# A change to a kernel

A Trainium2 kernel in raw Bass. Each change is traced through the code before it is run; then its result is given, and at the end why.

## The inputs

From the reference program:

~~~python
D_MODEL = 1024
BATCH = 1
SEQ = 256
DEPTH = 1
N_META = 16
NORM_EPS = 1e-6
DA_HEADS = 8
DA_HEAD_DIM = 64
DA_V_DIM = 2 * DA_HEAD_DIM
DA_QK = DA_HEADS * 2 * DA_HEAD_DIM
DA_V = DA_HEADS * DA_V_DIM
Q_BLOCK = 128
ALIBI_SLOPES = tuple(2.0 ** (-8.0 * (h + 1) / DA_HEADS) for h in range(DA_HEADS))
DN_HEADS = 8
DN_HEAD_DIM = 128
DN_QK = DN_HEADS * DN_HEAD_DIM
DN_V = DN_HEADS * DN_HEAD_DIM
DN_CONV = 4
DN_CHUNK = 64
N_GROUPS = 4
EXPERTS_PER_GROUP = 8
N_EXPERTS = N_GROUPS * EXPERTS_PER_GROUP
D_EXPERT = 256
TOP_K = 2
IN_SIZES = (DA_QK, DA_QK, DA_V, DN_QK, DN_QK, DN_V, DN_V, DN_HEADS, DN_HEADS, D_MODEL, D_MODEL)
IN_OFFSETS = tuple(int(s) for s in np.cumsum(IN_SIZES)[:-1])
W_IN_COLS = int(sum(IN_SIZES))
kernel_name = "hybrid_diffattn_gdn_hmoe_block"
F32 = jnp.float32
~~~

The reference program's inputs, by name, type and shape:

~~~text
x: float32 [1, 256, 1024]
meta_tokens: float32 [16, 1024]
norm1_w: float32 [1, 1024]
w_in: float32 [1, 1024, 9232]
lambda_q1: float32 [1, 64]
lambda_k1: float32 [1, 64]
lambda_q2: float32 [1, 64]
lambda_k2: float32 [1, 64]
da_subln_w: float32 [1, 128]
dn_conv_w: float32 [1, 4, 3072]
dn_A_log: float32 [1, 8]
dn_dt_bias: float32 [1, 8]
dn_norm_w: float32 [1, 128]
w_branch_attn: float32 [1, 1024, 1024]
w_branch_dn: float32 [1, 1024, 1024]
w_out: float32 [1, 1024, 1024]
norm2_w: float32 [1, 1024]
router_group_w: float32 [1, 1024, 4]
router_group_b: float32 [1, 4]
router_expert_w: float32 [1, 1024, 32]
router_expert_b: float32 [1, 32]
expert_w_gate: float32 [1, 32, 1024, 256]
expert_w_up: float32 [1, 32, 1024, 256]
expert_w_down: float32 [1, 32, 256, 1024]
final_norm_w: float32 [1024]
~~~

## The kernel

This version passes the check below. Parts that the changes do not touch are left out, as marked.

~~~python
from contextlib import ExitStack
import math
import concourse.bass as bass
from concourse import mybir
P = 128
D = 1024
NC = D // P
Q = P // 2
META = 16
SEQ = 256
L = META + SEQ
TT = SEQ // P
H = 8
# ... lines 14 to 18 left out
N_GROUPS, PER_GROUP, N_EXPERTS, D_EXPERT = 4, 8, 32, 256
EPB = 4
N_BATCH = N_EXPERTS // EPB
CAP = P // EPB
UNIT = 2048
SLOTS = 12
TWINS = (0, 1, 2, 3, 4, 5, 8, 9)
# ... lines 26 to 44 left out
def hybrid_block(nc, x, meta_tokens, norm1_w, w_in, lambda_q1, lambda_k1, lambda_q2, lambda_k2, da_subln_w,
                 dn_conv_w, dn_A_log, dn_dt_bias, dn_norm_w, w_branch_attn, w_branch_dn, w_out, norm2_w,
                 router_group_w, router_group_b, router_expert_w, router_expert_b, expert_w_gate,
                 expert_w_up, expert_w_down, final_norm_w, out, dbg=None):
    with ExitStack() as ctx:
        def sem(name):
            return ctx.enter_context(nc.semaphore(name))
# ... lines 52 to 54 left out
        bank = [ctx.enter_context(nc.psum_tensor(f"bank{i}", [P, 512], F32)) for i in range(8)]
        top = [0]
        def at(start, *shape):
            n = math.prod(shape)
            ap = arena[:, start:start + n]
            if len(shape) == 2:
                return ap.rearrange("p (a b) -> p a b", b=shape[1])
            if len(shape) == 3:
                return ap.rearrange("p (a b c) -> p a b c", b=shape[1], c=shape[2])
            return ap
# ... lines 65 to 67 left out
        def new(*shape):
# ... lines 69 to 71 left out
            return at(start, *shape)
        ring = new(SLOTS, UNIT)
        w_hi = [rounded(f"w_hi{i}", (TSLOTS + i) * UNIT, NC, P) for i in range(NSPLIT)]
        w_lo = [rounded(f"w_lo{i}", (TSLOTS + i) * UNIT + D, NC, P) for i in range(NSPLIT)]
        spare = (TSLOTS + NSPLIT) * UNIT
        gx, gs = at(spare, 2, SEQ), at(spare + 2 * SEQ, 2, SEQ)
        S = at(spare + 4 * SEQ, H, P)
# ... lines 79 to 91 left out
        ssq, rstd = new(4), new(4)
        NCOL = 2 * H + 1
        blog, alog, dtb, eA, beta, g, sp, tmp17 = (new(NCOL) for _ in range(8))
# ... lines 95 to 106 left out
        yaT_start = top[0]
# ... lines 108 to 111 left out
        v_meta = at(spare, H, P)
        NPREP = 3
        dist, bias = new(TT, L), new(NPREP, L)
        prob = at(dv_start, 2, 2, L)
        wT = new(2, 3, P)
        vtmp = new(2, L)
        osq = at(dv_start + H * P + 6 * P, SEQ)
        rs_rows = at(FLOATS - FLOATS % 8 - L, L)
# ... lines 120 to 125 left out
        xin = at(dqk_start, 3, D)
        vec_rows = at(dqk_start + 3 * D, P)
        w_ba = at(dqk_start + 3 * D + P, NC, 16)
# ... lines 129 to 136 left out
        gbT = at(yaT_start, H, SEQ)
        mixT = gaT
        um = at(zone + 8 * 512, H, P)
        h_tok = at(uT_start, TT, D)
        u2_start = uT_start + 2 * UNIT + UNIT + 288
        u2T = at(u2_start, NC, SEQ)
        u2, u2T_all = at(u2_start, TT, D), at(dqk_start, NC, SEQ)
        top[0] = zone + UNIT
        r_w = at(uT_start + TT * D, NC, 36)
        down_twin = [at(u2_start + TT * D, UNIT), at(uT_start, UNIT)]
        r_b, norm2_pc = at(u2_start + TT * D + UNIT, 36), at(u2_start + TT * D + UNIT + 36, NC)
# ... lines 148 to 152 left out
        sc = new(12, TT)
        pick, pickw = new(TT, EPB, CAP), new(TT, EPB, CAP)
        pickT = new(TT, P)
        xg = new(NC, P)
        sil, hid, hidT = new(D_EXPERT), new(D_EXPERT), new(2, P)
        dsb = new(D)
        junk = dsb
        fnorm_b = new(D)
        ovcnt = new(2)
        ovi = new(1).bitcast(I32)
        ftmp = new(SEQ)
# ... lines 164 to 170 stand in the diff
        h_in, norms_in, stored = sem("h_in"), sem("norms_in"), sem("stored")
        slot_in = [sem(f"slot_in{i}") for i in range(SLOTS)]
        twin_in = {i: sem(f"twin_in{i}") for i in TWINS}
        ident_ready, const_ready = sem("ident_ready"), sem("const_ready")
        vec_T, vec_ready = sem("vec_T"), sem("vec_ready")
        ssq_ready, var_ready, rstd_ready, xn_ready = sem("ssq_ready"), sem("var_ready"), sem("rstd_ready"), sem("xn_ready")
        xT_ready, uT_ready = sem("xT_ready"), sem("uT_ready")
        ba_ready, ba_meta_ready, ba_spread, ba_logits = sem("ba_ready"), sem("ba_meta_ready"), sem("ba_spread"), sem("ba_logits")
        g_exp, g_ready, gc_ready, gc_copied, gate_cols = sem("g_exp"), sem("g_ready"), sem("gc_ready"), sem("gc_copied"), sem("gate_cols")
        cols_dve, lam_dot, lam_exp = sem("cols_dve"), sem("lam_dot"), sem("lam_exp")
        tile_ready, tile_copied, mixed = sem("tile_ready"), sem("tile_copied"), sem("mixed")
        tr_ready, tr_copied = sem("tr_ready"), sem("tr_copied")
        bias_ready, scores_ready, biased, nmax_ready, exp_ready, w_ready = (sem("bias_ready"), sem("scores_ready"), sem("biased"), sem("nmax_ready"), sem("exp_ready"), sem("w_ready"))
        o_ready, osq_ready, oss_ready = sem("o_ready"), sem("osq_ready"), sem("oss_ready")
        conv_ready, csig, silu_ready, csq_ready, css_ready, rs_ready, qk_ready, spread_ready, o_copied = (sem("conv_ready"), sem("csig"), sem("silu_ready"), sem("csq_ready"), sem("css_ready"), sem("rs_ready"), sem("qk_ready"), sem("spread_ready"), sem("o_copied"))
        gate_ready = sem("gate_ready")
        w_hi_ready, w_lo_ready, u_hi, u_lo = sem("w_hi_ready"), sem("w_lo_ready"), sem("u_hi"), sem("u_lo")
        yd_hi_ready, yd_lo_ready = sem("yd_hi_ready"), sem("yd_lo_ready")
        dn_pe = [sem("dn_pe_a"), sem("dn_pe_b")]
        dn_dve = [sem("dn_dve_a"), sem("dn_dve_b")]
        dn_act = [sem("dn_act_a"), sem("dn_act_b")]
        dn_pool = [sem("dn_pool_a"), sem("dn_pool_b")]
        dec_masked = [sem("dec_masked_a"), sem("dec_masked_b")]
        dve_step, act_step, pool_step = sem("dve_step"), sem("act_step"), sem("pool_step")
        ssq2_ready, var2_ready, rstd2_ready, u2_ready, hT_ps, hT_ready = (
            sem(n) for n in ("ssq2_ready", "var2_ready", "rstd2_ready", "u2_ready", "hT_ps", "hT_ready"))
        lgT_ps, lgT_ready, f_u2T_ps, f_u2T = sem("lgT_ps"), sem("lgT_ready"), sem("f_u2T_ps"), sem("f_u2T")
        logits_ready, r_exp_in, r_exp, assigned, ranked, routed = (sem("logits_ready"), sem("r_exp_in"), sem("r_exp"), sem("assigned"), sem("ranked"), sem("routed"))
        rank_ready, comb_ready, ovf_ready, ov_sum, ov_flag = sem("rank_ready"), sem("comb_ready"), sem("ovf_ready"), sem("ov_sum"), sem("ov_flag")
        picked, gathered, xg_a, xg_d, g_sig, hid_ready, hidT_ps, hidT_ready, down_a, down_d, combined = (
            sem(n) for n in ("picked", "gathered", "xg_a", "xg_d", "g_sig", "hid_ready", "hidT_ps", "hidT_ready",
                             "down_a", "down_d", "combined"))
# ... lines 203 to 214 stand in the diff
            return ring[:, u % TSLOTS, :].rearrange("p (c n) -> p c n", c=NC)
        def wait_split(eng, q):
            eng.wait_ge(w_hi_ready, q + 1)
            eng.wait_ge(w_lo_ready, q + 1)
        def split_source(eng, q):
            n = SPLIT[q]
            u, half = divmod(n, 2)
            eng.wait_ge(slot_in[u % TSLOTS], 16 * (u // TSLOTS + 1))
            if q >= NSPLIT:
                eng.wait_ge(tile_ready, SPLIT[q - NSPLIT] + 1)
            return unit(u)[:, :, half * P:(half + 1) * P]
        def split_high(q):
            nc.scalar.activation(w_hi[q % NSPLIT], split_source(nc.scalar, q), ACT.Copy).then_inc(w_hi_ready, 1)
# ... lines 228 to 238 left out
        def pair_of(e, odd):
            return gate_up_twin[e] if odd and 2 * e in TWINS else ring[:, 2 * e:2 * e + 2, :]
        def gate_up(e, odd):
            return pair_of(e, odd).rearrange("p m (c f) -> p c m f", c=NC)
        def down_in(e, odd):
            return down_twin[e] if odd and NC + e in TWINS else ring[:, NC + e, :]
        def down_of(e, odd):
            return down_in(e, odd).rearrange("p (c n) -> p c n", c=2)
        TOKENS = [slice(META + t * P, META + (t + 1) * P) for t in range(TT)] + [slice(0, META)]
# ... lines 248 to 285 left out
        def small(c, i, half):
            return work[c][i].rearrange("p h (a e) -> p a (h e)", a=1)[:, 0, half * 4 * Q:(half + 1) * 4 * Q].rearrange("p (h e) -> p h e", e=Q)
# ... lines 288 to 299 left out
        def done(engine, key, before=False):
# ... lines 301 to 303 left out
        def wait_step(eng, engine, key, before=False):
# ... lines 305 to 308 left out
        every, first_half, rest = slice(None), slice(0, H // 2), slice(H // 2, H)
        RESULTS = [[(every, every, slice(0, SEQ - P)), (every, first_half, slice(SEQ - P, SEQ))],
                   [(every, rest, slice(SEQ - P, SEQ))]]
        AFTER = 4
        filler = list(range(FIRST["dq"] + SLOTS_A, FIRST["yd"] - AFTER))
        after = list(range(FIRST["yd"] - AFTER, FIRST["yd"]))
# ... lines 315 to 319 left out
        for i, group in enumerate(groups):
            while given < 2 * len(filler) and given * (len(groups) - 4) < i * 2 * len(filler):
                MIX_ORDER.append(("half", (filler[given // 2], given % 2)))
# ... lines 323 to 326 left out
        MIX_ORDER += [("half", (filler[k // 2], k % 2)) for k in range(given, 2 * len(filler))]
        BEHIND = []
        held = []
        for what in MIX_ORDER:
            if what[0] == "half":
                n, half = what[1]
                if half == 0:
# ... lines 334 to 343 left out
        for i, n in enumerate(after):
            MIX_ORDER.append(("tile", n))
            BEHIND += [("split", n)] + ([("result", i)] if i < 2 else []) + [("tile", n)]
        block = ctx.enter_context(nc.Block())
        @block.sync
        def _(sp):
# ... lines 350 to 352 left out
            for u in range(N_UNITS):
# ... lines 354 to 363 left out
                sp.dma_start(unit(u), src[:, :, c0:c0 + 2 * P]).then_inc(slot_in[u % TSLOTS], 16)
# ... lines 365 to 374 left out
            def load_unit(first_expert, odd, s):
                signal = (twin_in if odd and s in TWINS else slot_in)[s]
                if s < NC:
                    e, m = divmod(s, 2)
                    src = (w_gate_e, w_up_e)[m]
                    dst = pair_of(e, odd)[:, m, :]
                else:
                    e = s - NC
                    src, dst = w_down_r, down_in(e, odd)
                sp.dma_start(dst, src[:, bass.ds(first_expert + e, 1), :].rearrange("p a x -> p (a x)")).then_inc(signal, 16)
# ... lines 385 to 399 left out
            for s in (0, 1, 4, 5):
                load_unit(EPB, True, s)
            for i, s in enumerate(out_slots):
                wait_tiles(s)
                load_unit(0, False, s)
                if i == 1:
                    load_unit(EPB, True, NC)
            sp.wait_ge(tile_ready, len(TILES))
            for s in (2, 3):
                load_unit(EPB, True, s)
            sp.wait_ge(gathered, 1)
            sp.wait_ge(u2_ready, TT)
            load_unit(EPB, True, NC + 1)
            def load_shared(first_expert, odd, slots):
                for s in slots:
                    if s not in TWINS:
                        load_unit(first_expert, odd, s)
            def load_twins(first_expert, odd, slots):
# ... lines 418 to 433 stand in the diff
            with sp.Fori(0, N_BATCH // 2 - 2) as pair:
                load_batch((2 * pair + 2) * EPB, False, 2 * pair + 1)
                load_batch((2 * pair + 3) * EPB, True, 2 * pair + 2)
            load_batch((N_BATCH - 2) * EPB, False, N_BATCH - 3)
            load_batch((N_BATCH - 1) * EPB, True, N_BATCH - 2, last=True)
            sp.wait_ge(ov_flag, 1)
            beyond = sp.value_load(ovi[0:1, 0:1], min_val=0, max_val=2 * SEQ)
            with sp.If(beyond > 0):
                with sp.Fori(0, N_EXPERTS) as e:
                    sp.wait_ge(combined, N_BATCH)
                    sp.wait_ge(f_y, e * 4 + 1)
                    sp.dma_start(ring[:, 0, :], w_gate_e[:, bass.ds(e, 1), :].rearrange("p a x -> p (a x)")).then_inc(f_in, 16)
                    sp.dma_start(ring[:, 1, :], w_up_e[:, bass.ds(e, 1), :].rearrange("p a x -> p (a x)")).then_inc(f_in, 16)
# ... lines 447 to 452 stand in the diff
        def _(pool):
            n_step = [0]
            def link(ins):
                n_step[0] += 1
# ... lines 457 to 482 left out
            for q in range(2):
                rows, cols = slice(q * Q, (q + 1) * Q), slice(q * Q, (q + 1) * Q)
                pool.tensor_copy(ident_c[rows, :], ident[rows, cols])
                link(pool.tensor_copy(block16_c[rows, :], block16[rows, cols]))
                link(pool.memset(off32_c[rows, :], 0.0))
                for b in range(2):
                    half = slice(q * Q + 32 * b, q * Q + 32 * b + 32)
                    link(pool.memset(off32_c[half, 32 * b:32 * b + 32], 1.0))
# ... lines 491 to 526 left out
            def dn(t, c, s):
# ... lines 528 to 531 left out
                hs = slice(4 * c, 4 * c + 4)
# ... lines 533 to 553 left out
        def _(pe):
# ... lines 555 to 573 left out
            def tile(n, chunks=range(NC)):
                kind, j = TILES[n]
                u, half = divmod(n, 2)
# ... lines 577 to 579 left out
                if chunks[0] == 0:
                    if n in SPLIT:
                        wait_split(pe, q)
                    else:
                        pe.wait_ge(slot_in[u % TSLOTS], 16 * (u // TSLOTS + 1))
# ... lines 585 to 638 left out
            for n in range(FIRST["aq"], FIRST["dq"]):
# ... lines 640 to 643 left out
                if n == FIRST["aq"] + 1:
                    pe.wait_ge(g_ready, 1)
                    real, own = slice(0, 2 * H), slice(2 * H, NCOL)
# ... lines 647 to 649 left out
                    pe.matmul(bank[5][:, 33:34], block16, g[:, own], start=True, stop=True).then_inc(gc_ready, 1)
            def att_scores(i):
# ... lines 652 to 656 left out
                for m in range(2):
                    half = slice(64 * m, 64 * m + 64)
# ... lines 659 to 721 left out
            def dn(t, c, s):
# ... lines 723 to 740 left out
                else:
                    cols = slice(META + t * P, META + (t + 1) * P)
# ... lines 743 to 801 left out
                elif s == "m":
                    for half in range(2):
                        last = pe.matmul(bank[2 + half][:, :], w[7][:, 0, :], um[:, 4 * half:4 * half + 4, :],
# ... lines 805 to 818 left out
            for what, arg in MIX_ORDER:
                if what == "tile":
                    tile(arg)
                elif what == "half":
# ... lines 823 to 849 left out
            def piece_seed(t, i):
                return pe.matmul(bank[2 * t + i // 2][:, (i % 2) * 256:(i % 2 + 1) * 256], ident,
                                 h_tok[:, t, i * 256:(i + 1) * 256], start=(i % 2 == 0), stop=False, skip_group_check=True)
# ... lines 853 to 876 left out
            def wait_weights(pair, odd, s):
                before = 16 * (N_UNITS // TSLOTS) if s < TSLOTS else 0
                if s not in TWINS:
                    pe.wait_ge(slot_in[s], (2 * pair + odd) * 16 + before + 16)
                elif odd:
# ... lines 882 to 888 stand in the diff
                    for c in range(4 * group, 4 * group + 4):
                        for t in range(TT):
                            last = pe.matmul(bank[6 + group][:, (c % 4) * P:(c % 4 + 1) * P], u2[:, t, c * P:(c + 1) * P],
                                             pick[:, t].rearrange("p e s -> p (e s)"), start=(t == 0), stop=(t == TT - 1))
                    last.then_inc(gathered, 1)
                    if first and group == 0:
# ... lines 895 to 897 left out
                for m, used in enumerate((gate_used, up_used)):
                    for s in range(m, NC, 2):
                        wait_weights(pair, odd, s)
                    for c in range(NC):
                        if m == 0 and c == 4:
                            pe.wait_ge(xg_d, b + 1)
                        for e in range(EPB):
                            last = pe.matmul(bank[4 + 2 * m][CAP * e:CAP * (e + 1), 0:D_EXPERT],
                                             xg[:, c, CAP * e:CAP * (e + 1)], gate_up(e, odd)[:, c, m],
                                             start=(c == 0), stop=(c == NC - 1), tile_position=(0, CAP * e))
                    last.then_inc(used, 1)
# ... lines 909 to 914 left out
                for fc in range(2):
                    last = pe.transpose(bank[5][:, (2 + fc) * P:(3 + fc) * P], hid.rearrange("p (q c) -> p c q", c=2)[:, fc], ident)
                last.then_inc(hidT_ps, 1)
                pe.wait_ge(hidT_ready, b + 1)
# ... lines 919 to 930 stand in the diff
                        last = pe.matmul(bank[2 * t + half][:, :], pickT[:, t, :], dsb[:, half * 512:(half + 1) * 512],
                                         start=False, stop=False, skip_group_check=True)
# ... lines 933 to 941 stand in the diff
                    pe.sem_inc(s, 1)
                for t in range(TT):
                    for c in range(NC):
                        last = pe.transpose(bank[4 + 2 * t + c // 4][:, (c % 4) * P:(c % 4 + 1) * P],
# ... lines 946 to 948 left out
                with pe.Fori(0, N_EXPERTS) as e:
# ... lines 950 to 958 left out
                    for t in range(TT):
                        for half in range(2):
                            k = 2 * t + half
                            for fc in range(2):
                                last = pe.matmul(bank[5][:, :], fhT[:, fc, t * P:(t + 1) * P], f_down[:, fc, half * 512:(half + 1) * 512],
# ... lines 964 to 966 left out
                            last = pe.matmul(bank[k][:, :], ident, dsb[:, 0:512], start=False, stop=False, skip_group_check=True)
                            last.then_inc(f_sum, 1)
        @block.scalar
        def _(act):
# ... lines 971 to 982 left out
            squares = at(zone, 3, D)
            for t in range(4):
                if t < 3:
                    rows = P if t < TT else META
                    act.activation(squares[0:rows, t, :], xin[0:rows, t, :], ACT.Square, accum_out=ssq[0:rows, t:t + 1]).then_inc(ssq_ready, 1)
                if t:
                    rows = P if t - 1 < TT else META
                    act.wait_ge(var_ready, t)
                    link(act.activation(rstd[0:rows, t - 1:t], ssq[0:rows, t - 1:t], ACT.Ln))
                    act.activation(rstd[0:rows, t - 1:t], rstd[0:rows, t - 1:t], ACT.Exp, scale=-0.5).then_inc(rstd_ready, 1)
            def decay_logs():
                act.wait_ge(ba_logits, 1)
                act.wait_ge(const_ready, 1)
                act.activation(beta, blog, ACT.Exp, scale=-1.0)
                act.activation(eA, eA, ACT.Exp)
                link(act.activation(sp, tmp17, ACT.Exp, scale=-1.0))
# ... lines 999 to 1004 left out
            def tile_out(n):
# ... lines 1006 to 1010 left out
                if kind == "ak":
                    if j == 0:
                        act.wait_ge(uT_ready, 3)
                    last = act.activation(akT[:, j, :], ps[:, 0:L], ACT.Copy)
                elif kind == "av":
                    if j >= 2:
                        act.wait_ge(tr_ready, j - 1)
                    last = act.activation(vtmp[:, j % 2, :], ps[:, 0:L], ACT.Copy)
                elif kind == "aq":
                    last = act.activation(aqT[:, j, :], ps[:, 0:SEQ], ACT.Copy)
                elif kind in ("dq", "dk", "dv"):
# ... lines 1022 to 1024 left out
                    act.activation(cbuf[:, c % 2, CONV - 1:], ps[:, 0:L], ACT.Copy)
# ... lines 1026 to 1029 left out
                    last = act.activation(acc[:, c % NACC, :], ps[:, 0:L], ACT.Copy, scale=tap(CONV - 1, c))
                else:
# ... lines 1032 to 1034 left out
                    if kind == "gate":
                        act.activation(gx[:, k % 2, :], ps[:, 0:SEQ], ACT.Copy, scale=0.5)
                    last = act.activation(gs[:, k % 2, :], ps[:, 0:SEQ], ACT.Tanh, scale=0.5)
                last.then_inc(tile_copied, 1)
            def tr_out(key):
# ... lines 1040 to 1042 left out
                if kind == "v":
                    act.activation(v_meta[0:META, i, :], ps[0:META, 0, :], ACT.Copy)
                    last = act.activation(v_tok[:, :, i, :], ps[:, 1:3, :], ACT.Copy)
                elif kind == "dv":
                    last = act.activation(dv_tok[:, :, i, :], ps[:, 1:3, :], ACT.Copy)
                else:
# ... lines 1049 to 1051 left out
                    act.activation(wT[0:META, i % 2, 0, :], ps[0:META, 0, :], ACT.Copy)
                    last = act.activation(wT[:, i % 2, 1:2 + t, :], ps[:, 1:2 + t, :], ACT.Copy)
# ... lines 1054 to 1057 left out
            for t in range(3):
                act.wait_ge(uT_ready, t + 1)
                act.activation(uT_hi[:, :, TOKENS[t]], uT[:, :, TOKENS[t]], ACT.Copy).then_inc(u_hi, 1)
# ... lines 1061 to 1081 left out
            def att_sq(h):
# ... lines 1083 to 1086 left out
                act.activation(osq, bank[5 + h % 2][:, 0:SEQ], ACT.Square).then_inc(osq_ready, 1)
# ... lines 1088 to 1092 left out
            def conv_sq(c):
# ... lines 1094 to 1096 left out
                act.activation(csq[:, c % 2, :], (dqT if c < H else dkT)[:, c % H, :], ACT.Square).then_inc(csq_ready, 1)
            def roots():
# ... lines 1099 to 1102 left out
                act.activation(rs_rows[0:NSS, :], rs_rows[0:NSS, :], ACT.Exp, scale=-0.5, bias=c_rs[0:NSS, :]).then_inc(rs_ready, 1)
            for m in range(SLOTS_A):
# ... lines 1105 to 1109 left out
                if 18 <= m < 26:
                    act.wait_ge(silu_ready, m - 2 + 1)
                    act.activation(dvT_meta[:, m - 18, :], acc[:, (m - 2) % NACC, 0:META], ACT.Copy)
# ... lines 1113 to 1124 left out
            def dn(t, c, s):
# ... lines 1126 to 1141 left out
                elif s == "s2":
                    for q in range(2):
                        last = act.activation(small(c, 6, 1)[q * Q:(q + 1) * Q, 0:n, :], diagonal(Y, q)[:, 0:n, :], ACT.Copy)
                elif s in ("s3", "s4", "s5"):
                    last = act.activation(small(c, 4 if s == "s4" else 5, 0)[:, 0:n, :], Xs[:, 0:n, :], ACT.Copy)
                elif s == "s7" and t == "meta":
                    for q in range(2):
                        last = act.activation(diagonal(w[0], q)[:, 0:n, :], Xs[q * Q:(q + 1) * Q, 0:n, :], ACT.Copy)
                elif s == "s7":
                    last = act.activation(small(c, 5, 1)[:, 0:n, :], Xs[:, 0:n, :], ACT.Copy)
                elif s in ("x1", "x2"):
                    last = act.activation(small(c, 5, 0)[:, 0:n, :], Zs[:, 0:n, :], ACT.Copy)
                elif s == "w" and t != "meta":
                    last = act.activation(w[6][:, 0:n, :], X[:, 0:n, :], ACT.Copy, scale=-1.0)
                elif s == "v":
                    last = act.activation(w[5][:, 0:n, :], Z[:, 0:n, :], ACT.Copy)
                elif s == "m":
                    last = act.activation(S[:, 0:4, :], X, ACT.Copy)
                elif s == "o":
                    last = act.activation(w[6][:, 0:n, :], Y[:, 0:n, :], ACT.Square)
                elif s == "q":
                    link(act.activation(w[7][:, 0:n, :], Z[:, 0:n, :], ACT.Ln, scale=1.0 / P, bias=c_eps))
                    last = act.activation(w[7][:, 0:n, :], w[7][:, 0:n, :], ACT.Exp, scale=-0.5)
                last.then_inc(dn_act[c], 1)
            act.wait_ge(qk_ready, N_DN)
            for what, arg in BEHIND:
# ... lines 1168 to 1174 left out
                elif what == "result":
                    wait_step(act, "pool", (TT - 1, arg, "q"))
                    for part in RESULTS[arg]:
                        last = act.activation(yd_hi[part], gateT[part], ACT.Copy)
# ... lines 1179 to 1185 left out
            act.dma_start(fnorm_b, final_norm_w.unsqueeze(0).broadcast_to([P, D])).then_inc(norms_in, 16)
# ... lines 1187 to 1190 left out
            def root(into, ready, src, k):
                link(act.activation(into[:, k:k + 1], src[:, k:k + 1], ACT.Ln))
                act.activation(into[:, k:k + 1], into[:, k:k + 1], ACT.Exp, scale=-0.5).then_inc(ready, 1)
            act.preload_act_table_set("natural_log_exp_and_others")
            for i in range(4):
                act.wait_ge(mixed, 16 + 2 * (i + 1))
                for t in range(TT):
                    last = act.activation(junk[:, t * 256:(t + 1) * 256] if i % 2 else junk[:, 512 + t * 256:768 + t * 256],
                                          h_tok[:, t, i * 256:(i + 1) * 256], ACT.Square, accum_out=ssq_part[:, t, i:i + 1])
# ... lines 1200 to 1203 left out
            link(act.activation(rstd[:, 0:TT], ssq[:, 0:TT], ACT.Ln))
            act.activation(rstd[:, 0:TT], rstd[:, 0:TT], ACT.Exp, scale=-0.5).then_inc(rstd2_ready, 1)
            act.wait_ge(rstd2_ready, 1)
            act.wait_ge(lgT_ps, 1)
            for t in range(TT):
                act.activation(u2[:, t, :].rearrange("p (c q) -> p q c", c=NC), h_tok[:, t, :].rearrange("p (q c) -> p q c", c=NC),
                               ACT.Copy, scale=rstd[:, t:t + 1]).then_inc(u2_ready, 1)
            act.wait_ge(r_exp_in, 1)
            act.activation(gd, gd, ACT.Exp).then_inc(r_exp, 1)
            act.wait_ge(r_exp_in, 2)
            act.activation(sc[:, 4, :], sc[:, 4, :], ACT.Exp).then_inc(r_exp, 1)
            act.preload_act_table_set("exp_and_others")
            act.wait_ge(ov_sum, 1)
# ... lines 1217 to 1223 stand in the diff
                last.then_inc(xg_a, 1)
                act.wait_ge(gate_used, b + 1)
# ... lines 1226 to 1234 stand in the diff
                    for fc in range(2):
                        act.wait_ge(f_h, e * 2 + fc + 1)
# ... lines 1237 to 1253 stand in the diff
            def link(ins):
                n_step[0] += 1
                ins.then_inc(dve_step, 1)
                dve.wait_ge(dve_step, n_step[0])
            def mark(ins):
                n_step[0] += 1
                ins.then_inc(dve_step, 1)
            def follow():
                dve.wait_ge(dve_step, n_step[0])
            tt, ts, stt = dve.tensor_tensor, dve.tensor_scalar, dve.scalar_tensor_tensor
            for t in range(4):
                if t < 3:
                    rows = P if t < TT else META
                    dve.wait_ge(ssq_ready, t + 1)
                    ts(ssq[0:rows, t:t + 1], ssq[0:rows, t:t + 1], 1.0 / D, EPS, ALU.mult, ALU.add).then_inc(var_ready, 1)
                if t:
                    rows = P if t - 1 < TT else META
                    dve.wait_ge(rstd_ready, t)
                    ts(xin[0:rows, t - 1, :], xin[0:rows, t - 1, :], rstd[0:rows, t - 1:t], None, ALU.mult).then_inc(xn_ready, 1)
            dve.wait_ge(vec_T, 1)
            dve.tensor_copy(vec[:, 0:V_CONV], bank[0][:, 0:V_CONV])
            ts(vec[:, V_CONV:N_VEC], bank[0][:, V_CONV:N_VEC], 0.5, None, ALU.mult).then_inc(vec_ready, 1)
# ... lines 1276 to 1294 left out
            own = slice(2 * H, NCOL)
            minus_lambda = lam[:, 5:6]
            def lambda_dots():
                dve.wait_ge(small_in, 16 * 8)
                dve.wait_ge(const_ready, 1)
                for v in (dtb, eA):
                    link(dve.tensor_tensor_reduce(tmp17[:, 0:H], v[:, 0:H], own_head, 1.0, 0.0, ALU.mult, ALU.add, v[:, own]))
# ... lines 1302 to 1309 left out
            def logits_of_meta():
                dve.wait_ge(ba_spread, 1)
                link(dve.tensor_tensor_reduce(tmp17[:, 0:H], bank[3][:, 0:H], own_head, 1.0, 0.0, ALU.mult, ALU.add, blog[:, own]))
                link(dve.tensor_tensor_reduce(tmp17[:, 0:H], bank[3][:, H:16], own_head, 1.0, 0.0, ALU.mult, ALU.add, alog[:, own]))
                link(tt(alog, alog, dtb, ALU.add))
                stt(tmp17, alog, -1.0, alog, ALU.mult, ALU.max).then_inc(ba_logits, 1)
                dve.wait_ge(lam_exp, 1)
                link(stt(lam[:, 4:5], lam[:, 2:3], -1.0, lam[:, 3:4], ALU.mult, ALU.add))
                link(ts(lam[:, 5:6], lam[:, 4:5], -LAMBDA_INIT, None, ALU.add))
            def decays():
                dve.wait_ge(g_exp, 1)
                link(ts(beta, beta, 1.0, None, ALU.add))
                link(dve.reciprocal(beta, beta))
                ts(nbeta, beta, -1.0, None, ALU.mult)
                link(stt(sp, alog, 0.0, sp, ALU.max, ALU.add))
                stt(g, sp, -1.0, eA, ALU.mult, ALU.mult).then_inc(g_ready, 1)
            def decay_sums():
# ... lines 1327 to 1329 left out
                ts(ngc, gc2[:, 0, :], -1.0, None, ALU.mult)
# ... lines 1331 to 1351 left out
            def conv(c):
                wait_tile_out(dve, FIRST["dq"] + c)
                a, x_ = acc[:, c % NACC, :], cbuf[:, c % 2, :]
                for k in range(CONV - 1):
                    last = stt(a, x_[:, k:k + L], tap(k, c), a, ALU.mult, ALU.add)
# ... lines 1357 to 1359 left out
            def silu(c):
# ... lines 1361 to 1366 left out
                stt(dst, s_, 1.0, a, ALU.add, ALU.mult).then_inc(silu_ready, 1)
# ... lines 1368 to 1380 left out
            def att_bias(i):
# ... lines 1382 to 1392 left out
                ts(nmax[:, i % 2, :], mx[:, i % 2, :], -SCALE, None, ALU.mult).then_inc(nmax_ready, 1)
            def att_w(i):
# ... lines 1395 to 1402 left out
                stt(a, a, r[:, 0:1], b, ALU.mult, ALU.add).then_inc(w_ready, 1)
# ... lines 1404 to 1450 left out
            def dn(t, c, s):
# ... lines 1452 to 1505 left out
                elif s == "t2":
                    tt(T[0:Q], Zs[0:Q], T[0:Q], ALU.add)
                    for q in range(2):
                        rows = slice(q * Q, (q + 1) * Q)
# ... lines 1510 to 1520 left out
                elif s == "o":
                    for h in range(n):
                        last = stt(S[:, 4 * c + h, :], S[:, 4 * c + h, :], egt[:, k0 + h:k0 + h + 1], X[:, h, :], ALU.mult, ALU.add)
                elif s == "q":
                    wait_step(dve, "act", (t, c, s))
                    flat = lambda a: a.rearrange("p h i -> p (h i)")
                    last = stt(flat(b(7)), flat(Y), vec[:, V_DNW:V_DNW + 1], flat(b(7)), ALU.mult, ALU.mult)
                last.then_inc(dn_dve[c], 1)
            dve.wait_ge(tr_copied, len(TR))
            for what, arg in BEHIND:
# ... lines 1531 to 1536 left out
                elif what == "result":
# ... lines 1538 to 1557 left out
            ts(ssq[:, 0:TT], ssq[:, 0:TT], 1.0 / D, EPS, ALU.mult, ALU.add).then_inc(var2_ready, 1)
# ... lines 1559 to 1564 left out
            sc_ = lambda i: sc[:, i, :]
            for t in range(TT):
                mark(stt(lg[:, t, :], bank[6][:, 256 + 64 * t:256 + 64 * t + 36], rstd[:, t:t + 1], r_b, ALU.mult, ALU.add))
            follow()
            link(dve.tensor_reduce(sc_(0), lg[:, :, 0:4], AX, ALU.max))
            def first(into, equal, n):
# ... lines 1571 to 1573 left out
                link(stt(into, count, 1.0, equal, ALU.is_equal, ALU.mult))
            link(tt(pen, lg[:, :, 0:4], wide(sc_(0), 4), ALU.is_equal))
            first(gsel, pen, 4)
            link(ts(pen, gsel, -1.0, -NEG, ALU.add, ALU.mult))
# ... lines 1578 to 1580 left out
            mark(last)
            follow()
            link(dve.tensor_reduce(sc_(1), me, AX, ALU.max))
            link(tt(eq, me, wide(sc_(1), 32), ALU.is_equal))
            first(e1, eq, 32)
            link(stt(me2, e1, 2 * NEG, me, ALU.mult, ALU.add))
            link(dve.tensor_reduce(sc_(2), me2, AX, ALU.max))
            link(tt(eq, me2, wide(sc_(2), 32), ALU.is_equal))
            first(e2, eq, 32)
# ... lines 1590 to 1593 left out
            link(ts(rank, bank[7][:, 0:64].rearrange("p (t k) -> p t k", t=TT), 1.0, None, ALU.add))
            link(tt(rank, rank, asg, ALU.mult))
            ts(rank, rank, -1.0, None, ALU.add).then_inc(rank_ready, 1)
            dve.wait_ge(rank_ready, 1)
            def make_pick(b):
                dve.wait_ge(gathered, b * 3 + 1)
                for t in range(TT):
                    last = tt(pick[:, t], slot_no.unsqueeze(1).broadcast_to([P, EPB, CAP]),
                              rank[:, t, bass.ds(b * EPB, EPB)].unsqueeze(2).broadcast_to([P, EPB, CAP]), ALU.is_equal)
                last.then_inc(pick_made, 1)
                dve.wait_ge(pick_made, b + 1)
            def routing_weights():
# ... lines 1606 to 1609 left out
                link(ts(sc_(6), sc_(4), 1.0, None, ALU.add))
                link(dve.reciprocal(sc_(6), sc_(6)))
                link(tt(sc_(6), sc_(6), sc_(5), ALU.mult))
                link(tt(sc_(7), sc_(6), sc_(4), ALU.mult))
                mark(tt(e1, e1, wide(sc_(6), 32), ALU.mult))
# ... lines 1615 to 1621 stand in the diff
                last.then_inc(picked, 1)
                dve.wait_ge(gathered, b * 3 + 3)
                tt(xg[:, 4:8, :], bank[7][:, :].rearrange("p (c i) -> p c i", i=P),
                   norm2_pc[:, 4:8].unsqueeze(2).broadcast_to([P, 4, P]), ALU.mult).then_inc(xg_d, 1)
                dve.wait_ge(gathered, b * 3 + 4)
                dve.tensor_copy(pickT, bank[5][:, 0:2 * P].rearrange("p (t i) -> p t i", t=TT))
                dve.wait_ge(g_sig, b + 1)
                stt(sil, sil, 1.0, bank[4][:, 0:D_EXPERT], ALU.add, ALU.mult).then_inc(hid_step, 1)
                dve.wait_ge(hid_step, b + 1)
                dve.wait_ge(up_used, b + 1)
                stt(hid, sil, 0.5, bank[6][:, 0:D_EXPERT], ALU.mult, ALU.mult).then_inc(hid_ready, 1)
# ... lines 1633 to 1645 stand in the diff
                dve.wait_ge(f_u2T_ps, 1)
                for t in range(TT):
                    for k in range(2):
                        last = tt(u2T_all[:, 4 * k:4 * k + 4, t * P:(t + 1) * P], bank[4 + 2 * t + k][:, :].rearrange("p (c i) -> p c i", i=P),
                                  norm2_pc[:, 4 * k:4 * k + 4].unsqueeze(2).broadcast_to([P, 4, P]), ALU.mult)
                last.then_inc(f_u2T, 1)
                with dve.Fori(0, N_EXPERTS) as e:
                    for fc in range(2):
                        dve.wait_ge(f_sig, e * 2 + fc + 1)
                        stt(ftmp, ftmp, 1.0, bank[4][:, 0:SEQ], ALU.add, ALU.mult).then_inc(f_step, 1)
                        dve.wait_ge(f_step, e * 2 + fc + 1)
                        stt(fhT[:, fc, :], ftmp, 0.5, bank[4][:, SEQ:2 * SEQ], ALU.mult, ALU.mult).then_inc(f_hT, 1)
                    for t in range(TT):
                        for half in range(2):
                            k = 2 * t + half
                            dve.wait_ge(f_y, e * 4 + k + 2)
# ... lines 1662 to 1677 stand in the diff
        'expert_w_down', 'final_norm_w']
_OUTS = [((1, SEQ, D), 'float32')]
def kernel(**inputs):
    import numpy as _np
# ... lines 1682 to 1697 left out
~~~

## The check

Each version is built for the chip and then run in the instruction-level simulator with its race detector on. The run must end, and the outputs must be finite and agree with the reference within bounds. A version can fail by a data race, a semaphore race, a deadlock, NaN or inf, wrong values, a read of memory that it has not written, or a refusal by the build. The simulator fills memory that was never written with NaN and refuses most reads of bytes that still belong to an earlier tile. The race detector takes semaphore waits and drains, with what follows from them, as order. Queue order serves between TensorE's matmuls and transposes, except in the row-tile case below; on another engine it does not order a compute instruction's write after an earlier compute instruction's read, whatever the distance. It also counts as data races, when nothing orders them, two engines on one PSUM bank and 32-partition quadrant, reads included; two matmuls from different row tiles of one tiling mode into one bank and quadrant; and two Pool instructions in which different Q7 cores both read or both write the same 16 partitions, the cores being counted from each operand's start partition. A wait on an engine's compute instruction covers its earlier compute instructions. Most reads of SBUF or PSUM bytes last written under another tensor's name are refused, padding included.

## Change 1, to the kernel above

~~~diff
--- before.py
+++ after.py
@@ -164,7 +164,7 @@
         fhT = new(2, SEQ)
         after_experts = -(-top[0] // 8) * 8
         gate_up_twin = [at(yaT_start, 2, UNIT), at(after_experts, 2, UNIT), at(u2_start - 2 * UNIT, 2, UNIT)]
-        result = at(yaT_start, TT, D)
+        result, osq2 = at(yaT_start, TT, D), at(u2_start - 2 * UNIT, TT, D)
         assert u2_start - 2 * UNIT >= uT_start + TT * D + NC * 36 and u2_start + TT * D + UNIT + 36 + NC <= yaT_start
         assert zone == yaT_start + UNIT and after_experts >= zone + 4096 and after_experts + 2 * UNIT <= FLOATS
         x_in, vec_in, wba_in, small_in = sem("x_in"), sem("vec_in"), sem("wba_in"), sem("small_in")
@@ -203,12 +203,15 @@
         gate_used, up_used, down_used, pick_made, hid_step, f_step = sem("gate_used"), sem("up_used"), sem("down_used"), sem("pick_made"), sem("hid_step"), sem("f_step")
         f_in, f_h, f_sig, f_hT, f_y, f_acc, f_sum = (sem(n) for n in ("f_in", "f_h", "f_sig", "f_hT", "f_y", "f_acc", "f_sum"))
         ssq3_ready, var3_ready, rstd3_ready, out_ready = sem("ssq3_ready"), sem("var3_ready"), sem("rstd3_ready"), sem("out_ready")
+        scaled, out_a = sem("scaled"), sem("out_a")
+        last_in, half_sum = sem("last_in"), sem("half_sum")
         w_in_v = w_in[0].rearrange("(c p) n -> p c n", p=P)
         branch_v = {k: w[0].rearrange("(c p) n -> p c n", p=P)
                     for k, w in (("ya", w_branch_attn), ("yd", w_branch_dn), ("out", w_out))}
         w_gate_e = expert_w_gate[0].rearrange("e (p c) f -> p e (c f)", c=NC)
         w_up_e = expert_w_up[0].rearrange("e (p c) f -> p e (c f)", c=NC)
         w_down_r = expert_w_down[0].rearrange("e (p c) n -> p e (c n)", c=2)
+        w_down_c = expert_w_down[0].rearrange("e (p c) n -> p e c n", c=2)
         w_down_e = expert_w_down[0].rearrange("e (c p) n -> p e c n", p=P)
         f_down = ring[:, 2, :].rearrange("p (c n) -> p c n", c=2)
         def unit(u):
@@ -418,16 +421,27 @@
                 for s in slots:
                     if s in TWINS:
                         load_unit(first_expert, odd, s)
+            def load_last(first_expert, used):
+                for half in range(2):
+                    cols = slice(half * 512, (half + 1) * 512)
+                    for e in range(EPB):
+                        if half == 0 and e == [i for i in range(EPB) if NC + i not in TWINS][0]:
+                            sp.wait_ge(down_used, 2 * used + 2)
+                        signal = last_in if half else twin_in[NC + e] if NC + e in TWINS else slot_in[NC + e]
+                        sp.dma_start(down_of(e, True)[:, :, cols],
+                                     w_down_c[:, first_expert + e, :, cols]).then_inc(signal, 16)
             def load_batch(first_expert, odd, used, first=False, last=False):
                 if not first:
                     load_twins(first_expert, odd, range(2, NC))
                 for m, released in enumerate((gate_used, up_used)):
                     sp.wait_ge(released, used + 1)
                     load_shared(first_expert, odd, range(m, NC, 2))
+                if last:
+                    load_last(first_expert, used)
+                    return
                 if not first:
                     load_twins(first_expert, odd, range(NC, SLOTS))
-                if not last:
-                    load_twins(first_expert + EPB, not odd, range(2))
+                load_twins(first_expert + EPB, not odd, range(2))
                 sp.wait_ge(down_used, 2 * used + 2)
                 load_shared(first_expert, odd, range(NC, SLOTS))
             load_batch(EPB, True, 0, first=True)
@@ -447,6 +461,8 @@
                     sp.dma_start(f_down, w_down_e[:, bass.ds(e, 1), :, :].rearrange("p a c f -> p (a c) f")).then_inc(f_in, 16)
             for t in range(TT):
                 sp.wait_ge(out_ready, t + 1)
+                if t:
+                    sp.wait_ge(out_a, 1)
                 sp.dma_start(out[0, t * P:(t + 1) * P, :], result[:, t, :]).then_inc(stored, 16)
             sp.wait_ge(stored, 16 * TT)
         @block.gpsimd
@@ -882,7 +898,18 @@
                     pe.wait_ge(twin_in[s], pair * 16 + 16)
                 else:
                     pe.wait_ge(slot_in[s], pair * 16 + before + 16)
-            def batch(pair, odd, first=False):
+            def combine_half(b, half):
+                pe.wait_ge(down_a, b + 1 + half)
+                if half:
+                    pe.wait_ge(down_d, b + 1)
+                for t in range(TT):
+                    last = pe.matmul(bank[2 * t + half][:, :], pickT[:, t, :], dsb[:, half * 512:(half + 1) * 512],
+                                     start=False, stop=False, skip_group_check=True)
+                    if half == 0 and t == TT - 1 or half == 1 and t == 0:
+                        last.then_inc(half_sum, 1)
+                if half:
+                    last.then_inc(combined, 1)
+            def batch(pair, odd, first=False, last_one=False):
                 b = 2 * pair + odd
                 pe.wait_ge(pick_made, b + 1)
                 for group in range(2):
@@ -919,12 +946,18 @@
                 for e in range(EPB):
                     wait_weights(pair, odd, NC + e)
                 for half in range(2):
+                    if last_one and half:
+                        combine_half(b, 0)
+                        pe.wait_ge(last_in, 16 * EPB)
                     for fc in range(2):
                         for e in range(EPB):
                             last = pe.matmul(bank[6 + half][CAP * e:CAP * (e + 1), :], hidT[:, fc, CAP * e:CAP * (e + 1)],
                                              down_of(e, odd)[:, fc, half * 512:(half + 1) * 512], start=(fc == 0), stop=(fc == 1),
                                              tile_position=(0, CAP * e))
                     last.then_inc(down_used, 1)
+                if last_one:
+                    combine_half(b, 1)
+                    return
                 for half in range(2):
                     pe.wait_ge(down_a if half == 0 else down_d, b + 1)
                     for t in range(TT):
@@ -933,9 +966,11 @@
                 last.then_inc(combined, 1)
             batch(0, 0, first=True)
             batch(0, 1)
-            with pe.Fori(1, N_BATCH // 2) as pair:
+            with pe.Fori(1, N_BATCH // 2 - 1) as pair:
                 for odd in range(2):
                     batch(pair, odd)
+            batch(N_BATCH // 2 - 1, 0)
+            batch(N_BATCH // 2 - 1, 1, last_one=True)
             beyond = pe.value_load(ovi[0:1, 0:1], min_val=0, max_val=2 * SEQ)
             with pe.If(beyond > 0):
                 for s in (f_y, f_hT, f_sum):
@@ -1217,7 +1252,7 @@
             link(act.activation(junk[:, 0:TT * 32], bank[5][:, 0:TT * 32], ACT.Copy, accum_out=ovcnt[:, 0:1]))
             act.activation(ovi, ovcnt[:, 0:1], ACT.Copy).then_inc(ov_flag, 1)
             act.wait_ge(norms_in, 16 * 6)
-            def batch(b):
+            def batch(b, last_one=False):
                 act.wait_ge(gathered, b * 3 + 2)
                 for c in range(4):
                     last = act.activation(xg[:, c, :], bank[6][:, c * P:(c + 1) * P], ACT.Copy, scale=norm2_pc[:, c:c + 1])
@@ -1226,9 +1261,13 @@
                 act.activation(sil, bank[4][:, 0:D_EXPERT], ACT.Tanh, scale=0.5).then_inc(g_sig, 1)
                 act.wait_ge(down_used, 2 * b + 1)
                 act.activation(dsb[:, 0:512], bank[6][:, :], ACT.Copy).then_inc(down_a, 1)
+                if last_one:
+                    act.wait_ge(down_used, 2 * b + 2)
+                    act.activation(dsb[:, 512:768], bank[7][:, 0:256], ACT.Copy).then_inc(down_a, 1)
             batch(0)
-            with act.Fori(1, N_BATCH) as b:
+            with act.Fori(1, N_BATCH - 1) as b:
                 batch(b)
+            batch(N_BATCH - 1, last_one=True)
             beyond = act.value_load(ovi[0:1, 0:1], min_val=0, max_val=2 * SEQ)
             with act.If(beyond > 0):
                 with act.Fori(0, N_EXPERTS) as e:
@@ -1237,17 +1276,22 @@
                         act.activation(ftmp, bank[4][:, 0:SEQ], ACT.Tanh, scale=0.5).then_inc(f_sig, 1)
                 act.wait_ge(f_sum, N_EXPERTS * 4 + 1)
             act.preload_act_table_set("natural_log_exp_and_others")
+            def squares(t, half):
+                return act.activation(osq2[:, t, half * 512:(half + 1) * 512], bank[2 * t + half][:, :], ACT.Square,
+                                      accum_out=sc[:, 8 + half, t:t + 1])
+            act.wait_ge(half_sum, 1)
+            for t in range(TT):
+                squares(t, 0)
+            act.wait_ge(half_sum, 2)
+            squares(0, 1).then_inc(ssq3_ready, 1)
             act.wait_ge(combined, N_BATCH)
-            for t in range(TT):
-                if t:
-                    act.wait_ge(ssq3_ready, t)
-                for half in range(2):
-                    last = act.activation(junk[:, half * 512:(half + 1) * 512], bank[2 * t + half][:, :], ACT.Square,
-                                          accum_out=sc[:, 8 + half, t:t + 1])
-                last.then_inc(ssq3_ready, 1)
+            squares(1, 1).then_inc(ssq3_ready, 1)
             for t in range(TT):
                 act.wait_ge(var3_ready, t + 1)
                 root(rstd, rstd3_ready, ssq, t)
+            act.wait_ge(rstd3_ready, TT)
+            act.wait_ge(scaled, 2)
+            act.activation(result[:, 1, 0:512], result[:, 1, 0:512], ACT.Copy, scale=rstd[:, 1:2]).then_inc(out_a, 1)
         @block.vector
         def _(dve):
             n_step = [0]
@@ -1615,7 +1659,7 @@
                 link(tt(e2, e2, wide(sc_(7), 32), ALU.mult))
                 tt(comb, e1, e2, ALU.add).then_inc(comb_ready, 1)
                 dve.wait_ge(comb_ready, 1)
-            def after_pick(b):
+            def after_pick(b, last_one=False):
                 for t in range(TT):
                     last = tt(pickw[:, t], pick[:, t],
                               comb[:, t, bass.ds(b * EPB, EPB)].unsqueeze(2).broadcast_to([P, EPB, CAP]), ALU.mult)
@@ -1633,13 +1677,18 @@
                 dve.wait_ge(hidT_ps, b + 1)
                 dve.tensor_copy(hidT, bank[5][:, 2 * P:4 * P].rearrange("p (t i) -> p t i", t=2)).then_inc(hidT_ready, 1)
                 dve.wait_ge(down_used, 2 * b + 2)
-                dve.tensor_copy(dsb[:, 512:D], bank[7][:, :]).then_inc(down_d, 1)
+                if last_one:
+                    dve.tensor_copy(dsb[:, 768:D], bank[7][:, 256:512]).then_inc(down_d, 1)
+                else:
+                    dve.tensor_copy(dsb[:, 512:D], bank[7][:, :]).then_inc(down_d, 1)
             make_pick(0)
             routing_weights()
             after_pick(0)
-            with dve.Fori(1, N_BATCH) as b:
+            with dve.Fori(1, N_BATCH - 1) as b:
                 make_pick(b)
                 after_pick(b)
+            make_pick(N_BATCH - 1)
+            after_pick(N_BATCH - 1, last_one=True)
             beyond = dve.value_load(ovi[0:1, 0:1], min_val=0, max_val=2 * SEQ)
             with dve.If(beyond > 0):
                 dve.wait_ge(ovf_ready, 1)
@@ -1662,16 +1711,27 @@
                             dve.wait_ge(f_sum, e * 4 + k + 1)
                             dve.tensor_scalar(dsb[:, 0:512], bank[5][:, :], ovf[:, t, bass.ds(e, 1)], None, ALU.mult).then_inc(f_acc, 1)
                 dve.wait_ge(f_sum, N_EXPERTS * 4 + 1)
-            for t in range(TT):
+            def weighted(t, half):
+                cols = slice(half * 512, (half + 1) * 512)
+                return tt(result[:, t, cols], bank[2 * t + half][:, :], fnorm_b[:, cols], ALU.mult)
+            def variance(t):
                 dve.wait_ge(ssq3_ready, t + 1)
                 link(tt(ssq[:, t:t + 1], sc[:, 8, t:t + 1], sc[:, 9, t:t + 1], ALU.add))
                 ts(ssq[:, t:t + 1], ssq[:, t:t + 1], 1.0 / D, EPS, ALU.mult, ALU.add).then_inc(var3_ready, 1)
+            dve.wait_ge(half_sum, 1)
+            for t in range(TT):
+                weighted(t, 0).then_inc(scaled, 1)
+            dve.wait_ge(half_sum, 2)
+            weighted(0, 1).then_inc(scaled, 1)
+            variance(0)
+            dve.wait_ge(combined, N_BATCH)
+            weighted(1, 1).then_inc(scaled, 1)
+            variance(1)
+            dve.wait_ge(scaled, 4)
             for t in range(TT):
                 dve.wait_ge(rstd3_ready, t + 1)
-                for half in range(2):
-                    cols = slice(half * 512, (half + 1) * 512)
-                    last = stt(result[:, t, cols], bank[2 * t + half][:, :], rstd[:, t:t + 1], fnorm_b[:, cols], ALU.mult, ALU.mult)
-                last.then_inc(out_ready, 1)
+                own = result[:, t, 512 * t:D]
+                ts(own, own, rstd[:, t:t + 1], None, ALU.mult).then_inc(out_ready, 1)
 _INS = ['x', 'meta_tokens', 'norm1_w', 'w_in', 'lambda_q1', 'lambda_k1', 'lambda_q2', 'lambda_k2', 'da_subln_w',
         'dn_conv_w', 'dn_A_log', 'dn_dt_bias', 'dn_norm_w', 'w_branch_attn', 'w_branch_dn', 'w_out', 'norm2_w',
         'router_group_w', 'router_group_b', 'router_expert_w', 'router_expert_b', 'expert_w_gate', 'expert_w_up',
~~~

### Trace

1. The diff, hunk by hunk.
 - Arena: `osq2` is added over `u2_start - 2 * UNIT`, TT x D = 2048 floats.
 - Semaphores `scaled`, `out_a`, `last_in`, `half_sum`, and the DRAM view `w_down_c`.
 - SP: `load_last` splits the last batch's down weights into column halves. `load_batch` calls it and returns.
 - SP stores: an `out_a` wait before the t=1 store.
 - PE: `combine_half`, `last_one`, the loop shortened to pairs 1..2, and pair 3 unrolled.
 - ACT: the last batch also copies `bank[7][:, 0:256]` into `dsb[:, 512:768]`. The final squares are split by half into `osq2`, and ACT scales `result[:, 1, 0:512]`.
 - DVE: the last batch copies only `bank[7][:, 256:512]`. The final stage weights by `fnorm_b` from PSUM into `result`, then scales in SBUF.

2. `osq2` shares its start with `gate_up_twin[2]`, which holds slots 4 and 5 for odd batches. Could a late DMA or a PE read meet the squares? The first square waits `half_sum` >= 1. That increment sits on a PE matmul issued after batch 7's gate and up matmuls, and those waited on the twin semaphores. The Trainium skill (TensorE page) states that matmuls complete in program order. The kernel's assert keeps the region above `h_tok` and `r_w`. `result` lies over `gate_up_twin[0]` and is ordered the same way. Both closed.

3. `load_last(28, 6)`. TWINS contains 8 and 9, so the first e with NC + e outside TWINS is 2. Half 0: e=0 and e=1 go to `down_twin` and signal `twin_in[8]`, `twin_in[9]`. Batch 5 was the last reader of those buffers, and `up_used` >= 7 (batch 6) was already awaited, so it is past. At e=2 SP waits `down_used` >= 14, which covers both halves of batch 6. Then e=2 and e=3 fill slots 10 and 11. Half 1 signals `last_in` four times, 64 in all.

4. PE counts for batch 7. `twin_in[8]` needs 3*16+16 = 64, and odd batches 1, 3, 5, 7 give four loads = 64. `slot_in[10]` needs 7*16+16, that is eight expert loads, and half 0 supplies the eighth. Half 1 of the matmul waits `last_in` >= 16*4 = 64, the full sum, so a partial count cannot satisfy it. Shapes: `down_of(e, True)[:, :, cols]` is 128 x 2 x 512, and `w_down_c[:, 28+e, :, cols]` is the same. No hang here.

5. PE combine. `combine_half(7, 0)` waits `down_a` >= 8: one per batch 0..7, met by ACT's first copy in batch 7. `half_sum` becomes 1 at t=1, so banks 0 and 2 are final. `combine_half(7, 1)` waits `down_a` >= 9 and `down_d` >= 8. `half_sum` becomes 2 on bank 1, and `combined` becomes 8 on bank 3. For half=1, t=1 the inner condition is false, so that matmul carries only the `combined` increment. Could the early combine block `down_used` 16? It needs only ACT's copy after `down_used` >= 15, which PE has already posted. No cycle.

6. The loops elsewhere: PE runs batches 0 and 1, pairs 1 and 2, then 6 and 7. ACT and DVE run 0, then 1..6, then 7. All give eight batches. `dsb[:, 0:512]` is read by `combine_half(7, 0)` and not overwritten by either 256-column copy.

7. Who reads bank 7 at the end of batch 7? ACT:
 `act.wait_ge(down_used, 2 * b + 2)` then `act.activation(dsb[:, 512:768], bank[7][:, 0:256], ACT.Copy)`.
 DVE:
 `dve.wait_ge(down_used, 2 * b + 2)` then `dve.tensor_copy(dsb[:, 768:D], bank[7][:, 256:512])`.
 With b = 7 both wait for 16, the same PE increment. Does anything order one after the other? ACT's previous instruction is the copy of bank 6, signalled on `down_a`. DVE does not wait on `down_a` between there and its copy. DVE signals `down_d` only afterwards, and ACT has no wait on `down_d`. Only PE joins them, at `combine_half(7, 1)`, after both. The columns are disjoint, but both touch bank 7 on all four quadrants. The Trainium skill's PSUM page says that a ScalarE read together with a VectorE read on one bank and quadrant is a collision, even at disjoint columns. The check counts reads too. This is a bank conflict without order.

8. In the previous code, ACT read bank 6 and DVE read bank 7 in this place, so the pair never shared a bank. The conflict is new.

9. The final stage. After `half_sum` >= 1, ACT runs `squares(0, 0)` reading bank 0 and `squares(1, 0)` reading bank 2. DVE, after the same `half_sum` >= 1, runs `weighted(0, 0)` and `weighted(1, 0)` on banks 0 and 2. DVE's first wait on ACT is `ssq3_ready` >= 1 inside `variance(0)`, which follows `weighted(0, 1)`. ACT waits on `var3_ready` only after all squares. So banks 0, 2 and 1 are read by both engines with nothing between them. Bank 3 is likewise read by `squares(1, 1)` and `weighted(1, 1)`, both gated only by `combined` and what came before. The old code had DVE read PSUM only after `rstd3_ready`, which followed ACT's squares. That order went with the removed `stt` loop.

10. The SBUF side of the tail. ACT's scale of `result[:, 1, 0:512]` waits `scaled` >= 2, which are the two half-0 products, and `rstd3_ready` >= 2. DVE scales `result[:, 0, 0:1024]` and `result[:, 1, 512:1024]` after `scaled` >= 4. The pieces are disjoint. The t=1 store waits `out_ready` 2 and `out_a` 1. `fnorm_b` reaches DVE through ACT's `norms_in` wait, then `down_a`, PE and `half_sum`. Values agree algebraically: (y * w) * rstd.

11. Legality. `weighted` has one PSUM input and one SBUF input in fp32, which the engine may take. The ACT copies read PSUM and write SBUF. Four more semaphores are few beside the printed list. No refusal is visible.

12. Weighing: counts, shapes and SBUF lifetimes hold, and no hang or wrong value shows. The unordered ACT and DVE reads of bank 7 come first in the run, followed by those of banks 0 to 3. No wait orders either pair on any schedule, so a detector based on order should report it. The forecast is a data race, met at bank 7 in the last batch.

Verdict before the run: it fails with a data race (chance of passing: 3 in 100).

### Result

The version failed with a data race.

~~~text
PsumBankConflict: PSUM bank conflict (core 0): Activation READ(bank7) and the earlier DVE READ(bank7) both use PSUM bank 7, partitions 0-31, and nothing orders them: the earlier instruction is DVE instruction #709 and engine Activation is only synchronized with DVE instructions through #708.
Prior Instruction I-7956 : DVE TensorCopy wait:S[down_used]>=16 out=[dt.float32@arena_49_set+46528:[[53100, 128], [1, 256]]] in=[dt.float32@bank7_set+256:[[512, 128], [1, 256]]]  update:S[down_d]++1
Current Instruction I-6493 : ACT Activation wait:S[down_used]>=16 out=[dt.float32@arena_49_set+46272:[[53100, 128], [1, 256]]] in=[dt.float32@bank7_set:[[512, 128], [1, 256]], 0, 1, 0] func=ActivationFunctionType.Copy  update:S[down_a]++1
~~~

## Trying a fix

Step 7 found this fault: I-7956 is DVE's copy of bank 7 columns 256-511, I-6493 ACT's copy of 0-255, both after `down_used` >= 16; ACT's order reaches DVE #708, not #709. Step 9's banks 0-3 need the same one-way order, so DVE follows ACT.

~~~diff
--- before.py
+++ after.py
@@ -1282,5 +1282,5 @@
             act.wait_ge(half_sum, 1)
             for t in range(TT):
-                squares(t, 0)
+                squares(t, 0).then_inc(ssq3_ready, 1)
             act.wait_ge(half_sum, 2)
             squares(0, 1).then_inc(ssq3_ready, 1)
@@ -1679,4 +1679,5 @@
                 dve.wait_ge(down_used, 2 * b + 2)
                 if last_one:
+                    dve.wait_ge(down_a, b + 2)
                     dve.tensor_copy(dsb[:, 768:D], bank[7][:, 256:512]).then_inc(down_d, 1)
                 else:
@@ -1713,8 +1714,9 @@
                 dve.wait_ge(f_sum, N_EXPERTS * 4 + 1)
             def weighted(t, half):
+                dve.wait_ge(ssq3_ready, TT * half + t + 1)
                 cols = slice(half * 512, (half + 1) * 512)
                 return tt(result[:, t, cols], bank[2 * t + half][:, :], fnorm_b[:, cols], ALU.mult)
             def variance(t):
-                dve.wait_ge(ssq3_ready, t + 1)
+                dve.wait_ge(ssq3_ready, TT + t + 1)
                 link(tt(ssq[:, t:t + 1], sc[:, 8, t:t + 1], sc[:, 9, t:t + 1], ALU.add))
                 ts(ssq[:, t:t + 1], ssq[:, t:t + 1], 1.0 / D, EPS, ALU.mult, ALU.add).then_inc(var3_ready, 1)
~~~

`down_a` reaches 9 only after ACT's bank 7 copy. `ssq3_ready` counts 1 to 4 for banks 0, 2, 1, 3, and each `weighted` waits for its own bank's square; `variance` needs 3 and 4. ACT waits for DVE only at `var3_ready`, after all squares, so no cycle appears. No space is added. The remaining risk is a fault that the first report hid, in the split loads or left-out lines. Chance of passing: 86 in 100.

The patched version passed the check.

The pass confirms the order at bank 7 and banks 0 to 3 together; neither set was tested alone, and the patched version was not run on a chip. It cures the fault with the order each bank needs, giving up the overlap of the two bank 7 copies and of square and product on one bank. "ACT waits for DVE only at `var3_ready`" is false: `act.wait_ge(scaled, 2)` follows, also after all squares.

## Why change 1 failed

The deciding rule is in the check and in the Trainium skill's PSUM page: two engines on one bank and quadrant must be ordered, two reads included. A shared PE increment orders each reader after PE, but not one reader after the other. Before the change each engine evacuated a bank of its own, and the final products waited for `rstd3_ready`.

A chip would be exposed too. That page measured ScalarE and VectorE reads of one bank and quadrant, disjoint columns included, as raising `PSUM_COLLISION` and mostly returning wrong data. Here one increment releases both copies, so overlap is likely.

The trace in hindsight. The forecast was right. Step 7 decided it, and the message names the pair that it found.

Step 9's second fault, in banks 0 to 3, was not reported, since the run stopped at bank 7. By the code it is real. In the patched version each `weighted` waits for the square of its own bank, through `ssq3_ready` at 1 to 4.

The patch leaves `load_last`, `last_in` and `osq2` as the change wrote them, so its pass supports steps 2 to 4 in the simulator.

To carry over. When a PSUM evacuation or a final pass is split between ACT and DVE, list the banks each engine touches after a shared PE increment. Require an order by waits or drains, directly between the two engines or through a third, wherever a bank and quadrant repeat, even for two reads of disjoint columns.
